# A change to a kernel

A Trainium2 kernel in Tile for eight cores. Each change is traced through the code before it is run; then its result is given, and at the end why.

## The inputs

From the reference program:

~~~python
D_MODEL = 1024
BATCH = 1
SEQ = 256
DEPTH = 2
GRID_W = 64
CTX_LEN = 256
MIX_WIDTH = 2 * D_MODEL
SSD_WIDTH = D_MODEL
SSD_HEAD_DIM = 64
SSD_HEADS = SSD_WIDTH // SSD_HEAD_DIM
SSD_GROUPS = 2
SSD_HPG = SSD_HEADS // SSD_GROUPS
SSD_STATE = 128
SSD_CHUNK = 128
CONV_K = 3
CONV_CH = SSD_WIDTH + 2 * SSD_GROUPS * SSD_STATE
GLA_HEADS = 4
GLA_V_WIDTH = MIX_WIDTH - SSD_WIDTH
GLA_K_WIDTH = GLA_V_WIDTH // 2
GLA_DK = GLA_K_WIDTH // GLA_HEADS
GLA_DV = GLA_V_WIDTH // GLA_HEADS
GLA_GATE_RANK = 16
GLA_GATE_NORM = 16.0
GLA_CHUNK = 64
D_FF = 4 * D_MODEL
EPS = 1e-6
IN_COLS = (2 * SSD_WIDTH + 2 * SSD_GROUPS * SSD_STATE + 2 * SSD_HEADS
           + 2 * GLA_K_WIDTH + 2 * GLA_V_WIDTH + 2 * GLA_GATE_RANK)
kernel_name = 'hybrid_ssd_gla_prefix_dit_block'
_drawn_inputs = setup_float32
def setup_float32(seed: int = 0) -> dict:
    key = jax.random.key(0)
    ks = jax.random.split(key, 24)
    D = D_MODEL
    f32 = jnp.float32
    def nrm(k, shape, scale):
        return jax.random.normal(k, shape, f32) * scale
    dt0 = jnp.exp(jax.random.uniform(ks[10], (DEPTH, 2, SSD_HEADS), f32)
                  * (math.log(0.1) - math.log(0.001)) + math.log(0.001))
    return {
        'x': nrm(ks[0], (BATCH, SEQ, D), 1.0),
        'c': nrm(ks[1], (BATCH, D), 1.0),
        'ctx': nrm(ks[2], (BATCH, CTX_LEN, D), 1.0),
        'c_ctx': nrm(ks[3], (D,), 1.0),
        'w_ada': nrm(ks[4], (DEPTH, D, 6 * D), 0.5 * D ** -0.5),
        'b_ada': nrm(ks[5], (DEPTH, 6 * D), 0.02),
        'norm1_g': 1.0 + nrm(ks[6], (DEPTH, D), 0.02),
        'w_in': nrm(ks[7], (DEPTH, D, IN_COLS), D ** -0.5),
        'conv_w': nrm(ks[8], (DEPTH, CONV_K, CONV_K, CONV_CH), 1.0 / CONV_K),
        'conv_b': nrm(ks[9], (DEPTH, CONV_CH), 0.02),
        'dt_bias': dt0 + jnp.log(-jnp.expm1(-dt0)),
        'a_log': jnp.log(jax.random.uniform(ks[11], (DEPTH, 2, SSD_HEADS), f32, minval=1.0, maxval=16.0)),
        'd_skip': 1.0 + nrm(ks[12], (DEPTH, 2, SSD_HEADS), 0.02),
        'ssd_norm_g': 1.0 + nrm(ks[13], (DEPTH, SSD_WIDTH), 0.02),
        'gla_w2': nrm(ks[14], (DEPTH, 2, GLA_GATE_RANK, GLA_K_WIDTH), GLA_GATE_RANK ** -0.5),
        'gla_b2': nrm(ks[15], (DEPTH, 2, GLA_K_WIDTH), 0.02),
        'gla_norm_g': 1.0 + nrm(ks[16], (DEPTH, GLA_DV), 0.02),
        'w_out': nrm(ks[17], (DEPTH, MIX_WIDTH, D), MIX_WIDTH ** -0.5),
        'norm2_g': 1.0 + nrm(ks[18], (DEPTH, D), 0.02),
        'w_ff1': nrm(ks[19], (DEPTH, D, D_FF), D ** -0.5),
        'w_ff2': nrm(ks[20], (DEPTH, D_FF, D), D_FF ** -0.5),
        'final_norm_g': 1.0 + nrm(ks[21], (D,), 0.02),
    }
def setup_float32(seed=0):
    import zlib
    import numpy as np
    out = dict(_drawn_inputs(seed))
    spreads = {}
    factors = {'norm1_g': 4.978,
     'conv_b': 26.261,
     'd_skip': 200.0,
     'ssd_norm_g': 52.018,
     'gla_b2': 8.0,
     'gla_norm_g': 26.95,
     'norm2_g': 12.348,
     'final_norm_g': 20.732}
    for name, (base, spread) in spreads.items():
        noise = np.random.default_rng([zlib.crc32(name.encode()), seed]).standard_normal(out[name].shape)
        drawn = base * np.exp(spread * noise) if base else spread * noise
        out[name] = __import__('jax').numpy.asarray(drawn.astype(out[name].dtype))
    for name, factor in factors.items():
        out[name] = (out[name] * factor).astype(out[name].dtype)
    return out
def setup_inputs():
    return {k: jnp.asarray(v).astype(jnp.bfloat16) for k, v in setup_float32(0).items()}
~~~

## The kernel

This version passes the check below. Parts that the changes do not touch are left out, as marked.

~~~python
import numpy as np
import ml_dtypes
from concourse import mybir
import concourse.bass as bass
BF = mybir.dt.bfloat16
F32 = mybir.dt.float32
U8 = mybir.dt.uint8
AF = mybir.ActivationFunctionType
OP = mybir.AluOpType
AX = mybir.AxisListType
G8 = [list(range(8))]
EPS = 1e-6
# ... lines 13 to 28 left out
def _consts():
# ... lines 30 to 44 left out
    cb = np.concatenate([ms.reshape(128, 128), rm, im] + [q.astype(np.float32) for q in sq], axis=1).astype(ml_dtypes.bfloat16)
# ... lines 46 to 48 left out
    same = (ii // 64) == (jj // 64)
# ... lines 50 to 54 left out
        self.eng, self.key, self.strict, self.pin, self.last = eng, key, strict, pin, None
# ... lines 56 to 64 left out
def bc(ap, axis, n):
    a = ap.unsqueeze(axis)
    s = list(a.shape)
    s[axis] = n
    return a.broadcast_to(s)
def kernel(tc, ins, outs):
    nc = tc.nc
    P_ = nc.gpsimd
# ... lines 73 to 75 left out
        tc.add_manual_dep(a.ins, b.ins.name, NOSYNC, reason=why)
    strict = set()
    V, S_, T_ = Eng(nc.vector, "V", strict, after), Eng(nc.scalar, "S", strict, after), Eng(nc.tensor, "T", strict, after)
# ... lines 79 to 86 left out
    ca, cb, mg = _consts()
# ... lines 88 to 90 left out
    with tc.sbuf_pool(name="per", bufs=1) as per, tc.sbuf_pool(name="wk", bufs=2) as wk, \
# ... lines 92 to 94 left out
        cur = {"s": 0}
        OWN = ("raw", "xbc", "qd", "em", "ug", "pay", "rec", "Hb", "Sb")
        def WT(shape, dt, name):
            nb = int(np.prod(shape[1:])) * (4 if dt == F32 else 2)
            if name.startswith(OWN):
                return wk.tile(shape, dt, name=name, tag=name, bufs=1)
            if nb <= 512:
                return wk.tile(shape, dt, name=name, tag=name, bufs=2)
            tag, b = ("k1", 6) if nb <= 1024 else ("k2", 4) if nb <= 2048 else ("k4", 2)
            tag += str(cur["s"])
            return wk.tile(shape, dt, name=name, tag=tag, bufs=b)
        def PS(name, dt=F32, small=False, shape=(128, 512), s=None):
            if "alt" in cur:
                cur["alt"] = s = 1 - cur["alt"]
            tag, b = ("ps0", 4) if small or (cur["s"] if s is None else s) == 0 else ("ps1", 4)
            return pp.tile(list(shape), dt, name=name, tag=tag, bufs=b)
# ... lines 111 to 119 left out
        def hold(i, prev):
            tc.add_manual_dep(i.ins, prev.ins.name, SYNC, reason="paced load")
# ... lines 122 to 160 left out
        P_.dma_start(out=rows1[0:96, :], in_=ins["b_ada"][:, :].rearrange("l (k p) -> (l k) p", p=128))
        P_.dma_start(out=rows1[96:112, :], in_=ins["norm1_g"][:, :].rearrange("l (k p) -> (l k) p", p=128))
        P_.dma_start(out=rows1[112:128, :], in_=ins["norm2_g"][:, :].rearrange("l (k p) -> (l k) p", p=128))
# ... lines 164 to 187 left out
        def load_win(l, names, held=None):
            src = ins["w_in"][l, :, :].rearrange("(k p) n -> p k n", p=128)
            for n in names:
                if n == "dt":
                    for d in range(2):
                        j = paced(Y_.dma_start(out=wdt[l][:, :, d, :], in_=src[:, :, bass.ds(pid * 2 + 2560 + 16 * d, 2)],
                                              allow_slow_non_contiguous=True))
                        if held:
                            hold(j, held)
                    continue
                if n == "ga":
                    j = paced(Y_.dma_start(out=wga[l][:], in_=src[:, :, 5664:5696]))
                else:
                    if n in ("B", "C"):
                        off = (pid // 4) * 128 + SEC[n]
                    elif n in ("q", "k"):
                        off = (pid // 2) * 128 + SEC[n]
                    else:
                        off = pid * 128 + SEC[n]
                    for q in range(l):
                        paced(Y_.dma_start(out=win[l][IDX[n]][:, 4 * q:4 * q + 4, :], in_=src[:, 4 * q:4 * q + 4, bass.ds(off, 128)]))
                    j = paced(Y_.dma_start(out=win[l][IDX[n]][:, 4 * l:8, :], in_=src[:, 4 * l:8, bass.ds(off, 128)]))
                if held:
                    hold(j, held)
        wout = []
        wf1, wf2 = [], []
        def load_wout(l, part=(0, 1), held=None):
            if len(wout) == l:
                wout.append([PT([128, 8, 1024], BF, f"wout{j}") for j in range(2)])
            for j in part:
                for q in range(8):
                    i = paced(Y_.dma_start(out=wout[l][j][:, q, :], in_=ins["w_out"][l, j * 1024 + q * 128:j * 1024 + (q + 1) * 128, :]))
                    if held:
                        hold(i, held)
        def load_f1(l, held=None):
# ... lines 223 to 228 left out
        def load_f2(l, held=None):
# ... lines 230 to 245 left out
        def alltoall(pairs, stream):
            with tc.collective(replica_groups=G8, shared_outs=[d for d, _ in pairs], sems=1, stream=stream) as cc:
                (rs,) = cc.sems
                inc = 0
                for d, sr in pairs:
                    inc += cc.remote_dma_broadcast_einops(d, sr, remote_sem=rs, rearrange="R p S f -> S p R f")
# ... lines 252 to 258 left out
        def alltoall2(dsts, srcs, stream):
            with tc.collective(replica_groups=G8, shared_outs=[d[:] for d in dsts], sems=2, stream=stream) as cc:
                incs = [cc.remote_dma_broadcast_einops(d[:], sr[:], remote_sem=rs, rearrange="R p S f -> S p R f")
# ... lines 262 to 264 left out
        def transp(rows, n, name, dt=F32):
            ps = PS("psT", BF, shape=(128, 128))
# ... lines 267 to 287 left out
        def TA(out, in_, func, **kw):
            kind = KIND[func]
            if tab["kind"] != kind:
                ld = nc.scalar.preload_act_table_set(SETN[kind])
                for f in tab["ops"]:
                    after(ld, f, "act table phase")
                if tab["load"] is not None:
                    after(ld, tab["load"], "act table phase")
                tab.update(kind=kind, load=ld, ops=[])
            i = S_.activation(out=out, in_=in_, func=func, **kw)
            after(i, tab["load"], "act table phase")
            tab["ops"].append(i)
            return i
        wsrc = PT([128, 512], BF, "wsrc")
        V.memset(wsrc[:], 0.0)
        def warm(n):
            ps = PS("warm")
            for _ in range(n):
                T_.matmul(ps[:], wsrc[:, 0:128], wsrc[:], start=True, stop=True, skip_group_check=True)
# ... lines 307 to 310 left out
        V.tensor_scalar(out=cmx[:], in0=csr[:], scalar1=-80.0, scalar2=None, op0=OP.max)
        cex = PT([128, 2], F32, "cex")
        TA(out=cex[:], in_=cmx[:], func=AF.Exp, scale=-1.0)
        cln = PT([128, 2], F32, "cln")
        TA(out=cln[:], in_=cex[:], func=AF.Ln, bias=oned[:])
        csg = PT([128, 2], F32, "csg")
        TA(out=csg[:], in_=cln[:], func=AF.Exp, scale=-1.0)
        V.tensor_tensor(out=cs[:], in0=csr[:], in1=csg[:], op=OP.mult)
        def ada_mm(ps, off, l, part, behind=None):
# ... lines 320 to 329 left out
        V.scalar_tensor_tensor(out=xsq[:], in0=xt[:], scalar=1.0, in1=xt[:], op0=OP.mult, op1=OP.mult, accum_out=xss[:])
        xln = PT([64, 1], F32, "xln")
        TA(out=xln[:], in_=xss[:], func=AF.Ln, scale=1.0 / 1024, bias=epsd[0:64, :])
        xrs = PT([64, 1], F32, "xrs")
        TA(out=xrs[:], in_=xln[:], func=AF.Exp, scale=-0.5)
        anegf = PT([128, 8], F32, "anegf")
        TA(out=anegf[:], in_=pbr[:, 1, :], func=AF.Exp)
# ... lines 337 to 339 left out
        V.tensor_scalar(out=xh[:], in0=xt[:], scalar1=xrs[:], scalar2=None, op0=OP.mult)
# ... lines 341 to 363 left out
        def ada_ex(ps, n, key, mid=None, behind=None):
# ... lines 365 to 375 left out
            def fin(l, part, off, stage=None):
# ... lines 377 to 386 left out
        def mkG(l, which):
            base = 96 + 16 * which + 8 * l
            ch = 1 if which == 0 else 4
            t = PT([128, 8, 2], F32, f"G{l}{which}")
            t1 = PT([128, 8, 2], F32, f"Gt{l}{which}")
            V.tensor_scalar(out=t1[:], in0=mod[l][:, ch, :, :], scalar1=1.0, scalar2=None, op0=OP.add)
            V.tensor_tensor(out=t[:], in0=t1[:], in1=bc(p1[:, base:base + 8], 2, 2), op=OP.mult)
            gsc[l, which] = t
# ... lines 395 to 406 left out
        p2 = transp(rows2, 38, "p2")
# ... lines 408 to 432 left out
        V.tensor_scalar(out=nb2[:], in0=p2[:, 34:38], scalar1=-1.0, scalar2=None, op0=OP.mult)
# ... lines 434 to 436 left out
        def rms_sq(s, eng="S"):
# ... lines 438 to 444 left out
        def rms_rs(sq):
            ps = PS("psn")
            for k in range(8):
                mm(ps, ps[:, 0:32], omean[0], sq[:, k, :], k == 0, k == 7)
            ln = WT([128, 32], F32, "nln")
            TA(out=ln[:], in_=ps[:, 0:32], func=AF.Ln, bias=epsd[:])
            rs = WT([128, 32], F32, "nrs")
            TA(out=rs[:], in_=ln[:], func=AF.Exp, scale=-0.5)
            return rs
        def norm_hg(s, l, which, eng="S"):
            cur["s"] = s
            if eng == "V":
                sq = rms_sq(s, eng)
            hg = WT([128, 8, 32], F32, "nhg")
            V.tensor_tensor(out=hg[:], in0=hres[s][:], in1=bc(gsc[l, which][:, :, 1 - s], 2, 32), op=OP.mult)
            return sq if eng == "V" else rms_sq(s), hg
        def norm_mod(s, l, which, sqhg, warmup=0, split=False):
            cur["s"] = s
            si = 1 - s
            sq, hg = sqhg
            rs = rms_rs(sq)
            warm(warmup)
            sh = mod[l][:, 0 if which == 0 else 3, :, si]
            h2 = WT([128, 8, 32], F32, "nh2")
            V.tensor_tensor(out=h2[:], in0=hg[:], in1=bc(rs[:], 1, 8), op=OP.mult)
            u = WT([128, 8 * 32], BF, "nu")
            V.tensor_tensor(out=u[:].rearrange("p (k t) -> p k t", k=8), in0=h2[:], in1=bc(sh, 2, 32), op=OP.add)
            if split:
                ugs = [WT([128, 4, 256], BF, "fu%d%d" % (s, q)) for q in range(2)]
                allgather2(ugs, [u[:, 128 * q:128 * q + 128] for q in range(2)], "R p (k t) -> S p k (R t)", s, dict(k=4))
                return ugs
            ug = WT([128, 8, 256], BF, "ug%d" % s)
            allgather(ug, u, "R p (k t) -> S p k (R t)", s, dict(k=8))
# ... lines 478 to 480 left out
        def steps(gen, n=100):
            s0 = cur["s"]
            for _ in range(n):
                if next(gen, "end") == "end":
                    break
            cur["s"] = s0
        TAPS = {0: [4, 3, 5], 1: [4, 0, 1, 2, 3, 5, 6, 7, 8]}
        def proj(l, ug, name, ps, off):
            o = ps[:, off:off + 256]
            for k in range(8):
                mm(ps, o, win[l][IDX[name]][:, k, :], kview(ug, k), k == 0, k == 7)
        class Conv:
# ... lines 493 to 497 left out
            def proj(a, n, eng):
                cur["s"] = a.s
                t = IDX[n]
                ps = PS("psraw")
                proj(a.l, a.ug, n, ps, 0)
                f = S_.copy if eng == "S" else V.tensor_copy
                a.first = f(out=a.raw[:, t, :], in_=ps[:, 0:256])
            def conv(a, n):
                cur["s"] = a.s
                t = IDX[n]
                ps = PS("pscv")
# ... lines 509 to 512 left out
                ov = ps[:, 0:256].rearrange("p (r c) -> p r c", r=nr)
                for i, tap in enumerate(taps):
                    dr, dc = tap // 3 - 1, tap % 3 - 1
                    r0, r1 = max(0, -dr), nr - max(0, dr)
                    c0, c1 = max(0, -dc), ncol - max(0, dc)
                    mm(ps, ov[:, r0:r1, c0:c1], diag[a.l][:, t, tap, :],
                       iv[:, r0 + dr:r1 + dr, c0 + dc:c1 + dc], i == 0, i == len(taps) - 1)
                a.cv[n] = ps
            def silu(a, n):
# ... lines 522 to 533 stand in the diff
        def phaseG(l, s, ug, g):
            cur["s"] = s
            psd = PS("psdt")
            for m in range(2):
                for k in range(8):
                    mm(psd, psd[:, m * 4:m * 4 + 4], ug[:, k, m * 128:(m + 1) * 128],
                       wdt[l][:, k, :, :].rearrange("p d h -> p (d h)"), m == 0 and k == 0, m == 1 and k == 7)
            psg = PS("psga")
# ... lines 542 to 547 left out
            V.tensor_tensor(out=dtr[:], in0=psd[:, 0:8].rearrange("p (m d h) -> p d m h", m=2, d=2),
                            in1=bc(pbr[:, 0, 4 * l:4 * l + 4].rearrange("p (d h) -> p d h", d=2), 2, 2), op=OP.add)
            dt = WT([128, 2, 2, 2], F32, "dt")
            TA(out=dt[:], in_=dtr[:], func=AF.Softplus)
            mdt = WT([128, 2, 4, 64], BF, "mdt")
            P_.tensor_tensor(out=mdt[:], in0=bc(msk, 2, 4), in1=bc(dt[:].rearrange("p d m h -> p d (m h)"), 3, 64), op=OP.mult)
            gab = WT([32, 256], BF, "gab")
            S_.copy(out=gab[:], in_=psg[0:32, 0:256])
            psl = PS("psla")
# ... lines 557 to 559 left out
            for d in range(2):
                TA(out=la[:, d, :], in_=psl[:, d * 256:(d + 1) * 256], func=AF.Softplus, scale=-1.0,
                   bias=nb2[:, 2 * l + d:2 * l + d + 1])
            g["dt"] = dt, mdt
            yield
            cur["s"] = s
            bcu = WT([128, 2, 256], F32, "bcu")
            V.tensor_tensor_scan(out=bcu[:, 0, :], data0=rm, data1=la[:, 0, :], initial=0.0, op0=OP.mult, op1=OP.add)
            V.tensor_tensor_scan(out=bcu[:, 1, ::-1], data0=rm, data1=la[:, 1, ::-1], initial=0.0, op0=OP.mult, op1=OP.add)
            g["bcu"] = bcu
        CS = {0: [0, 1, 2, 3], 1: [3, 2, 1, 0]}
        class Mix:
            def __init__(b, l, s, ug, A, G, full, prev=None):
                b.l, b.s, b.ug, b.A, b.G, b.full, b.prev = l, s, ug, A, G, full, prev
                b.nst = 4 if s == 0 else 3
            def k(b):
                cur["s"] = b.s
                psk = PS("psk")
                proj(b.l, b.ug, "k", psk, 0)
                b.psk = psk
            def kcopy(b):
                cur["s"] = b.s
                b.kt = WT([128, 256], BF, "kt")
                S_.copy(out=b.kt[:], in_=b.psk[:, 0:256])
            def q(b):
# ... lines 585 to 592 stand in the diff
                proj(b.l, b.ug, "k", psk, 0)
                proj(b.l, b.ug, "q", psk, 256)
                kqt = WT([128, 2, 256], BF, "kq")
                S_.copy(out=kqt[:].rearrange("p a t -> p (a t)"), in_=psk[:])
                b.kt, b.qt = kqt[:, 0, :], kqt[:, 1, :]
            def v(b, eng="S"):
                cur["s"] = b.s
                psv = PS("psv")
                for m in range(2):
                    for k in range(8):
                        mm(psv, psv[:, m * 128:(m + 1) * 128], b.ug[:, k, m * 128:(m + 1) * 128],
                           win[b.l][IDX["v"]][:, k, :], k == 0, k == 7)
                b.vp = WT([128, 2, 128], BF, "vp")
                (S_.copy if eng == "S" else V.tensor_copy)(out=b.vp[:], in_=psv[:, 0:256].rearrange("p (m n) -> p m n", m=2))
            def cols(b):
                b.cols1()
                b.cols2()
            def cols1(b):
                cur["s"] = b.s
                dt, b.mdt = b.G["dt"]
# ... lines 613 to 615 left out
                V.tensor_tensor(out=adt[:], in0=dt[:], in1=bc(aneg[:, 4 * b.l:4 * b.l + 4].rearrange("p (d h) -> p d h", d=2), 2, 2),
# ... lines 617 to 620 left out
                psc = PS("psc")
# ... lines 622 to 632 left out
                if b.full:
# ... lines 634 to 637 left out
                    for x, e in ((0, V), (1, P_)):
                        e.tensor_tensor(out=b.R[:, x, :, :], in0=bc(im, 1, 8), in1=bc(b.chl[:, x, :], 2, 64), op=OP.mult)
            def cols2(b):
                cur["s"] = b.s
                b.bcu = b.G["bcu"]
                b.bl = WT([128, 2, 4], F32, "bl")
# ... lines 644 to 649 stand in the diff
                                 in1=b.bcu[:].rearrange("p d (c i) -> p (d c) i", i=64), op=OP.subtract)
            def diff(b):
                cur["s"] = b.s
                psD = PS("psD")
                for x in range(2):
                    mm(psD, psD[:], sqf[:, 2, :], b.R[:, x, :, :].rearrange("p a i -> p (a i)"), x == 0, False)
                for x in range(2):
                    mm(psD, psD[:].rearrange("p (a i) -> p a i", a=8), nid[:], bc(b.chl[:, x, :], 2, 64), False, x == 1)
                b.psD = psD
            def exps(b):
                b.exps_a()
                b.exps_m()
            def exps_a(b):
                cur["s"] = b.s
                wst0 = WT([128, 8], F32, "wst0")
                TA(out=wst0[:], in_=b.dif[:], func=AF.Exp)
                b.dec = WT([128, 2, 2, 2, 2], F32, "dec")
                TA(out=b.dec[:].rearrange("p c d m h -> p (c d m h)"), in_=b.cc[:, 16:32], func=AF.Exp)
                b.gdec = WT([128, 2, 4], F32, "gdec")
                TA(out=b.gdec[:], in_=b.bl[:], func=AF.Exp, scale=-1.0 / 16)
                b.wst = WT([128, 8], F32, "wst")
                V.tensor_tensor(out=b.wst[:], in0=wst0[:], in1=b.dt[:].rearrange("p d m h -> p (d m h)"), op=OP.mult)
                b.wb = WT([128, 2, 4, 64], BF, "wb")
                P_.tensor_copy(out=b.wb[:].rearrange("p d a q -> p (d a) q"), in_=bc(b.wst[:], 2, 64))
                if b.full:
                    b.F = WT([128, 8], F32, "Fc")
                    TA(out=b.F[:], in_=b.cc[:, 0:8], func=AF.Exp)
# ... lines 677 to 683 stand in the diff
                    b.D = WT([128, 8, 64], F32, "D")
# ... lines 685 to 696 stand in the diff
                for d in range(2):
                    for m in range(2):
                        T_.transpose(pskt[:, (d * 2 + m) * 128:(d * 2 + m + 1) * 128], b.ke[:, d, m * 128:(m + 1) * 128], ident)
                keT = WT([128, 2, 2, 128], BF, "keT")
                (S_.copy if eng == "S" else V.tensor_copy)(out=keT[:].rearrange("p d m n -> p (d m n)"), in_=pskt[:])
                b.keT = keT
            def gupd(b):
                cur["s"] = b.s
                keT = b.keT
                b.psu = [PS("psu%d" % c2) for c2 in range(2)]
                for c2 in range(2):
                    sl = slice(64 * c2, 64 * c2 + 64)
                    for d in range(2):
# ... lines 710 to 738 stand in the diff
                for d in range(2):
                    for m in range(2):
                        sl = slice(m * 128, (m + 1) * 128)
                        mm(psat, psat[:, (d * 2 + m) * 128:(d * 2 + m + 1) * 128], b.ki[:, d, sl], b.qd[:, d, sl], True, True)
                b.attm = attms[b.s]
                V.copy_predicated(out=b.attm[:], mask=bc(mgl, 2, 2), data=psat[:].rearrange("p (d m i) -> p d m i", d=2, m=2))
            def tok(b, eng="S"):
                cur["s"] = b.s
                act = b.A.act
                psx = PS("psxb", BF)
                for t in range(2):
                    for m in range(2):
                        T_.transpose(psx[:, (2 * t + m) * 128:(2 * t + m + 1) * 128], act[:, t, m * 128:(m + 1) * 128], ident)
                b.xb = WT([128, 2, 2, 128], BF, "xb")
                (S_.copy if eng == "S" else V.tensor_copy)(out=b.xb[:].rearrange("p a m n -> p (a m n)"), in_=psx[:])
# ... lines 754 to 760 stand in the diff
                for c2 in range(2):
                    sl = slice(64 * c2, 64 * c2 + 64)
                    for m in range(2):
                        c = 2 * m + c2
# ... lines 765 to 771 stand in the diff
                b.pss = [PS("psst%d" % c2) for c2 in range(2)]
                for c2 in range(2):
                    sl = slice(64 * c2, 64 * c2 + 64)
                    for d in range(2):
                        for m in range(2):
                            if 2 * m + c2 in CS[d][:b.nst]:
                                mm(b.pss[c2], b.pss[c2][:, (2 * d + m) * 128:(2 * d + m + 1) * 128], b.xb[sl, 1, m, :],
                                   b.xw[sl, d, 2 * m:2 * m + 2, :].rearrange("p h q -> p (h q)"), True, True)
            def rec(b):
                cur["s"] = b.s
                Hc, b.entry, b.fin = {}, {0: {}, 1: {}}, {}
                for d in range(2):
                    Hc[d], b.entry[d][CS[d][0]] = b.prev.fin[d] if b.prev else (None, zst)
                for i in range(b.nst):
                    for d in range(2):
# ... lines 787 to 794 stand in the diff
                            for h in range(2):
# ... lines 796 to 808 stand in the diff
                b.psyo = PS("psyo")
                yo = b.psyo[:].rearrange("p (d m n) -> p d m n", d=2, m=2)
                for c2 in range(2):
                    sl = slice(64 * c2, 64 * c2 + 64)
                    for d in range(2):
                        for m in range(2):
                            c = 2 * m + c2
                            mm(b.psyo, yo[sl, d, m, :], CT[:, c * 64:(c + 1) * 64], b.entry[d][c][:], True, True)
                b.tt = WT([128, 2, 2, 128], BF, "yt")
                V.tensor_tensor(out=b.tt[:].rearrange("p d m (h q) -> p (d m h) q", h=2),
                                in0=b.psyo[:].rearrange("p (a q) -> p a q", a=8), in1=bc(b.F[:], 2, 64), op=OP.mult)
            def y0(b):
                cur["s"] = b.s
                xsT = b.A.act[:, 0, :]
                b.psy = [PS("psy%d" % c2) for c2 in range(2)]
                for c2 in range(2):
                    mm(b.psy[c2], b.psy[c2][:, 0:128].rearrange("p (m i) -> p m i", m=2), dskd[b.l][:],
                       xsT.rearrange("p (m c i) -> p m c i", m=2, c=2)[:, :, c2, :], True, False)
                for c2 in range(2):
                    sl = slice(64 * c2, 64 * c2 + 64)
                    for h in range(2):
                        hs = slice(64 * h, 64 * h + 64)
                        for m in range(2):
                            for d in range(2):
                                mm(b.psy[c2], b.psy[c2][hs, m * 64:(m + 1) * 64], b.xb[sl, 0, m, hs], b.M[sl, d, 2 * m + h, :], False, False)
            def y1(b):
                cur["s"] = b.s
                for c2 in range(2):
                    sl = slice(64 * c2, 64 * c2 + 64)
                    for m in range(2):
                        for d in range(2):
                            if b.entry[d][2 * m + c2] is not zst:
                                mm(b.psy[c2], b.psy[c2][:, m * 64:(m + 1) * 64], b.tt[sl, d, m, :], ident[sl, sl], False, False)
                pay = b.A.pay
                for c2 in range(2):
                    zv = pay[:, :, 0, :].rearrange("p (m c e) t -> p m c e t", m=2, c=2)[:, :, c2, :, :]
                    V.tensor_tensor(out=zv, in0=b.psy[c2][:, 0:128].rearrange("p (m e t) -> p m e t", m=2, e=2), in1=zv, op=OP.mult)
            def o(b):
                cur["s"] = b.s
                pay = b.A.pay
                pso = PS("pso")
# ... lines 850 to 854 left out
                inter = [(d, c) for d in range(2) for c in CS[d] if b.gentry[d].get(c) is not None]
                for n_, (d, c) in enumerate(inter):
                    mm(pso, pso[:, c * 64:(c + 1) * 64], b.gentry[d][c][:], b.qd[:, d, c * 64:(c + 1) * 64], False, n_ == len(inter) - 1)
                S_.copy(out=pay[:, :, 1, :], in_=pso[:, 0:256].rearrange("p (r t) -> p r t", r=8))
            def send(b):
                cur["s"] = b.s
                pay = b.A.pay
                b.got = WT([128, 8, 3, 32], BF, "rec%d" % b.s)
                alltoall([(b.got[:].rearrange("p r a t -> p r (a t)"), pay[:].rearrange("p r a t -> p r (a t)"))], b.s)
        def outproj(l, s, rec, eng="S"):
            cur["s"] = s
            si = 1 - s
            ysq = WT([128, 8, 2, 32], BF, "osq")
            if eng == "S":
                S_.activation(out=ysq[:], in_=rec[:, :, 0:2, :], func=AF.Square)
            else:
                V.tensor_tensor(out=ysq[:], in0=rec[:, :, 0:2, :], in1=rec[:, :, 0:2, :], op=OP.mult)
# ... lines 872 to 880 stand in the diff
            psA = PS("psoA")
            def ssd(ct):
                cur["s"] = s
                for g in range(2):
                    for r in range(4 * g, 4 * g + 4):
                        mm(psA, psA[:, (g * 8 + ct) * 32:(g * 8 + ct + 1) * 32], wout[l][0][:, r, ct * 128:(ct + 1) * 128], hg[:, 0, r, :],
# ... lines 887 to 891 left out
            pst = PS("psos")
# ... lines 893 to 898 left out
            TA(out=lns[:], in_=pv, func=AF.Ln, bias=epsd[:])
            rs = WT([128, 6, 32], F32, "ors")
            TA(out=rs[:], in_=lns[:], func=AF.Exp, scale=-0.5)
# ... lines 902 to 908 left out
            def m_hn():
                V.tensor_tensor(out=hn[:].rearrange("p (g s) t -> p g s t", g=4),
                                in0=hg[:, 1, :, :].rearrange("p (g s) t -> p g s t", g=4), in1=bc(rs[:, 2:6, :], 2, 2), op=OP.mult)
            def m_ta():
                V.tensor_tensor(out=ta[:], in0=psA[:].rearrange("p (g k t) -> p g k t", g=2, k=8), in1=bc(rs[:, 0:2, :], 2, 8), op=OP.mult)
            for f in (m_ta, m_hn) if eng == "V" else (m_hn, m_ta):
# ... lines 915 to 917 left out
            gate = bc(mod[l][:, 2, :, si], 2, 32)
# ... lines 919 to 922 left out
            ps = PS("psop")
            for ct in range(8):
                yield
                cur["s"] = s
                for r in range(8):
                    mm(ps, ps[:, ct * 32:(ct + 1) * 32], wout[l][1][:, r, ct * 128:(ct + 1) * 128], hn[:, r, :], r == 0, r == 7)
# ... lines 929 to 931 left out
            V.tensor_tensor(out=tmp[:], in0=ps[:, 0:256].rearrange("p (k t) -> p k t", k=8), in1=gate, op=OP.mult)
            V.tensor_tensor(out=hres[s][:], in0=tb[:], in1=tmp[:], op=OP.add)
        class Ffn:
# ... lines 935 to 941 left out
            def up(f, ct, ks=range(8)):
                cur["s"] = f.s
                if ks[0] == 0:
                    f.pf[ct] = PS("psf1")
                for k in ks:
                    mm(f.pf[ct], f.pf[ct][:, 0:256], wf1[f.l][:, k, ct * 128:(ct + 1) * 128], kview(f.u2, k), k == 0, k == 7)
                if ks[-1] == 7:
                    rl = WT([128, 256], BF, "rl")
                    S_.activation(out=rl[:], in_=f.pf[ct][:, 0:256], func=AF.Relu)
                    f.last = V.tensor_tensor(out=f.hid[:, ct, :], in0=rl[:], in1=f.pf[ct][:, 0:256], op=OP.mult)
            def down(f, c2, ks=range(4)):
                cur["s"] = f.s
                if f.snds is None:
# ... lines 955 to 964 left out
                if ks[-1] == 3:
                    for ci in range(2):
# ... lines 967 to 972 left out
                        else:
                            f.last = V.tensor_scalar(out=o, in0=i_, scalar1=g_, scalar2=None, op0=OP.mult)
# ... lines 975 to 981 left out
            def fin(f):
                cur["s"] = f.s
                ps, w = PS("psrs"), f.w
                for q in range(f.nsp):
                    for r in range(8):
                        mm(ps, ps[:, w * q:w * q + w], ident, f.rcvs[q][:, r, :], r == 0, r == 7)
                V.tensor_tensor(out=hres[f.s][:], in0=ps[:, 0:256].rearrange("p (k t) -> p k t", k=8), in1=hres[f.s][:], op=OP.add)
# ... lines 989 to 1001 left out
        a0, a1 = [Conv(0, s, ug[s]) for s in range(2)]
        b0 = Mix(0, 0, ug[0], a0, G0[0], True)
        b1 = Mix(0, 1, ug[1], a1, G0[1], True, b0)
        strict.update("TY")
        pace["n"] = 3
        load_wout(0)
# ... lines 1008 to 1012 left out
        steps(gG[0], 1)
        steps(gG[1], 1)
        b0.kq()
        steps(gG[0])
        steps(gG[1])
        b0.v()
        b0.cols()
        b1.cols()
        b1.kq()
        b1.v()
        a0.proj("xs", "S")
        b0.diff()
        a0.proj("B", "S")
        b1.diff()
        a0.proj("C", "S")
        b0.exps()
        b1.exps()
        b0.gstates()
        a1.proj("xs", "S")
        b0.gupd()
        b0.gatt()
        b0.grec()
        for n in ("xs", "B", "C"):
            a0.conv(n)
            a0.silu(n)
        a1.proj("B", "S")
        b0.tok()
        b0.cb()
        a0.zr()
        b0.states()
        b0.rec()
        a1.proj("C", "S")
        psa = PS("psada", small=True)
        ada_mm(psa, 0, 0, 1)
        ada0 = ada_ex(psa, 64, "b", behind=b0.pool)
        a1.conv("xs")
        a1.silu("xs")
        a1.conv("B")
# ... lines 1051 to 1084 stand in the diff
        sh = norm_hg(0, 0, 1)
        psa = PS("psada", small=True)
        ada_mm(psa, 0, 1, 0)
        g1 = outproj(0, 1, b1.got)
        steps(g1, 1)
        u2c = norm_mod(0, 0, 1, sh)
        steps(g1, 1)
        ada_mm(psa, 32, 1, 1)
        ada1 = ada_ex(psa, 96, "c", behind=b1.pool)
        steps(g1)
# ... lines 1095 to 1106 left out
        steps(dg, 2)
        fc.down(2)
        steps(dg, 1)
# ... lines 1110 to 1112 left out
        mkG(1, 0)
        ada1(1, 1, 32)
        mkG(1, 1)
        for ct in range(3):
            fl.up(ct)
        fc.fin()
# ... lines 1119 to 1121 left out
        for c2 in range(4):
            fl.down(c2)
            steps(dg, 1 + c2 % 2)
        fl.send()
        steps(dg)
# ... lines 1127 to 1129 left out
        bC = Mix(1, 0, ugc, aC, Gc, False)
        steps(gC, 1)
        bC.k()
        steps(gC, 1)
        bC.kcopy()
        bC.cols1()
        fl.fin()
        sh = norm_hg(1, 1, 0, "V")
        steps(gC)
        bC.cols2()
        bC.v("S")
        ugl = norm_mod(1, 1, 0, sh)
        aC.proj("xs", "V")
        aC.proj("B", "V")
        bC.exps()
        aC.conv("xs")
        aC.conv("B")
# ... lines 1147 to 1197 stand in the diff
        steps(outproj(1, 1, bL.got))
        warm(4)
        f = Ffn(1, 1, norm_mod(1, 1, 1, norm_hg(1, 1, 1), 7, True))
        for h in range(2):
            for ct in range(4):
                f.up(ct, range(4 * h, 4 * h + 4))
# ... lines 1204 to 1210 left out
        warm(6)
        f.fin()
        sq = WT([128, 8, 4, 32], BF, "fsq")
        S_.activation(out=sq[:, :, 0:2, :], in_=bc(hres[1][:], 2, 2), func=AF.Square)
        V.tensor_tensor(out=sq[:, :, 2:4, :], in0=bc(hres[1][:], 2, 2), in1=bc(hres[1][:], 2, 2), op=OP.mult)
        hg = WT([128, 8, 32], BF, "nhg")
        V.tensor_tensor(out=hg[:], in0=hres[1][:], in1=bc(p2[:, 0:8], 2, 32), op=OP.mult)
        pst = PS("psft")
        for k in range(8):
            mm(pst, pst[:, 0:1], sq[:, k, :, :].rearrange("p q t -> p (q t)"), omean[0][:, 0:1], k == 0, k == 7)
        pso = PS("psfo", BF)
        for k in range(8):
            q = k // 2
            T_.transpose(pso[32 * q:32 * q + 32, (k % 2) * 128:(k % 2) * 128 + 128], hg[:, k, :], ident, tile_position=(0, 32 * q))
        lnf = WT([128, 1], F32, "lnf")
        TA(out=lnf[:], in_=pst[:, 0:1], func=AF.Ln, bias=epsd[:])
        rsf = WT([128, 1], F32, "rsf")
        TA(out=rsf[:], in_=lnf[:], func=AF.Exp, scale=-0.5)
        fo = PT([128, 256], BF, "fo")
        V.tensor_scalar(out=fo[:], in0=pso[:, 0:256], scalar1=rsf[:], scalar2=None, op0=OP.mult)
        fg = PT([128, 8, 256], BF, "fg")
        allgather(fg, fo, "R p f -> S p R f", 1)
# ... lines 1233 to 1235 left out
~~~

## The check

Each version is built for the chip and then run in the instruction-level simulator with its race detector on. The run must end, and the outputs must be finite and agree with the reference within bounds. A version can fail by a data race, a semaphore race, a deadlock, NaN or inf, wrong values, a read of memory that it has not written, or a refusal by the build. The simulator fills memory that was never written with NaN and refuses most reads of bytes that still belong to an earlier tile. Tile gives a tile its slot at its first write; tiles of one tag take their slots in the order in which the code first writes them, while other ready work may be reordered; a deadlock over slots is found when the kernel is built. The race detector takes semaphore waits and drains, with what follows from them, as order. Queue order serves between TensorE's matmuls and transposes, except in the row-tile case below; on another engine it does not order a compute instruction's write after an earlier compute instruction's read, whatever the distance. It also counts as data races, when nothing orders them, two engines on one PSUM bank and 32-partition quadrant, reads included; two matmuls from different row tiles of one tiling mode into one bank and quadrant; and two Pool instructions in which different Q7 cores both read or both write the same 16 partitions, the cores being counted from each operand's start partition. A wait on an engine's compute instruction covers its earlier compute instructions. Most reads of SBUF or PSUM bytes last written under another tensor's name are refused, padding included.

## Change 1, to the kernel above

~~~diff
--- before.py
+++ after.py
@@ -522,12 +522,18 @@
                 cur["s"] = a.s
                 t = IDX[n]
                 TA(out=a.act[:, t, :], in_=a.cv[n][:, 0:256], func=AF.Silu, bias=p2[:, 28 + 2 * t + a.l:29 + 2 * t + a.l])
-            def zr(a, s=None):
+            def zr(a, s=None, act=True):
                 cur["s"] = a.s
                 a.pay = WT([128, 8, 3, 32], BF, "pay%d" % a.s)
                 ps = PS("pszr", s=s)
                 proj(a.l, a.ug, "z", ps, 0)
                 proj(a.l, a.ug, "r", ps, 256)
+                a.pszr = ps
+                if act:
+                    a.zact()
+            def zact(a):
+                cur["s"] = a.s
+                ps = a.pszr
                 TA(out=a.pay[:, :, 0:3:2, :].rearrange("p r a t -> p a r t"),
                    in_=ps[:].rearrange("p (a r t) -> p a r t", a=2, r=8), func=AF.Silu)
         lastG = {}
@@ -585,8 +591,11 @@
                 cur["s"] = b.s
                 psq = PS("psq")
                 proj(b.l, b.ug, "q", psq, 0)
+                b.psq = psq
+            def qcopy(b):
+                cur["s"] = b.s
                 b.qt = WT([128, 256], BF, "qt")
-                S_.copy(out=b.qt[:], in_=psq[:, 0:256])
+                S_.copy(out=b.qt[:], in_=b.psq[:, 0:256])
             def kq(b):
                 cur["s"] = b.s
                 psk = PS("pskq")
@@ -644,6 +653,10 @@
                 bcu4 = b.bcu[:].rearrange("p d (c i) -> p d c i", i=64)
                 V.tensor_copy(out=b.bl[:, 0, :], in_=bcu4[:, 0, :, 63])
                 V.tensor_copy(out=b.bl[:, 1, :], in_=bcu4[:, 1, :, 0])
+                if not b.full:
+                    b.nbl = WT([128, 2, 4], F32, "nbl")
+                    V.tensor_scalar(out=b.nbl[:], in0=b.bl[:], scalar1=-1.0 / 16, scalar2=None, op0=OP.mult)
+                    return
                 b.dd = WT([128, 2, 256], F32, "gdd")
                 P_.tensor_tensor(out=b.dd[:].rearrange("p d (c i) -> p (d c) i", i=64),
                                  in0=bc(b.bl[:].rearrange("p d c -> p (d c)"), 2, 64),
@@ -677,7 +690,13 @@
                     b.ki = WT([128, 2, 256], BF, "gei")
                     TA(out=b.ki[:], in_=b.bcu[:], func=AF.Exp, scale=1.0 / 16)
                 b.ke = WT([128, 2, 256], BF, "gee")
-                TA(out=b.ke[:], in_=b.dd[:], func=AF.Exp, scale=-1.0 / 16)
+                if b.full:
+                    TA(out=b.ke[:], in_=b.dd[:], func=AF.Exp, scale=-1.0 / 16)
+                else:
+                    for d in range(2):
+                        for c in range(4):
+                            sl = slice(64 * c, 64 * c + 64)
+                            TA(out=b.ke[:, d, sl], in_=b.bcu[:, d, sl], func=AF.Exp, scale=1.0 / 16, bias=b.nbl[:, d, c:c + 1])
                 if b.full:
                     b.qd = WT([128, 2, 256], BF, "qd%d" % b.s)
                     TA(out=b.qd[:], in_=b.bcu[:], func=AF.Exp, scale=-1.0 / 16, bias=lnq[:])
@@ -685,12 +704,15 @@
                     S_.activation(out=b.D[:].rearrange("p a i -> p (a i)"), in_=b.psD[:], func=AF.Relu, scale=-1.0)
                     b.M = WT([128, 2, 4, 64], BF, "em%d" % b.s)
                     TA(out=b.M[:].rearrange("p d a i -> p (d a) i"), in_=b.D[:], func=AF.Exp, scale=-1.0)
-            def exps_m(b):
-                V.tensor_tensor(out=b.ke[:], in0=bc(b.kt[:], 1, 2), in1=b.ke[:], op=OP.mult)
-                if b.full:
+            def exps_m(b, part=0, eng=None):
+                if part in (0, 1):
+                    V.tensor_tensor(out=b.ke[:], in0=bc(b.kt[:], 1, 2), in1=b.ke[:], op=OP.mult)
+                if b.full and part in (0, 1):
                     V.tensor_tensor(out=b.ki[:], in0=bc(b.kt[:], 1, 2), in1=b.ki[:], op=OP.mult)
+                if b.full and part in (0, 2):
                     V.tensor_tensor(out=b.qd[:], in0=bc(b.qt[:], 1, 2), in1=b.qd[:], op=OP.mult)
-                    V.tensor_tensor(out=b.M[:], in0=b.M[:], in1=b.mdt[:], op=OP.mult)
+                if b.full and part in (0, 3):
+                    (eng or V).tensor_tensor(out=b.M[:], in0=b.M[:], in1=b.mdt[:], op=OP.mult)
             def gstates(b, eng="S"):
                 cur["s"] = b.s
                 pskt = PS("pskt", BF)
@@ -710,29 +732,33 @@
                         for m in range(2):
                             mm(b.psu[c2], b.psu[c2][:, (2 * d + m) * 128:(2 * d + m + 1) * 128], keT[sl, d, m, :], b.vp[sl, m, :],
                                True, True)
-            def grec(b):
-                cur["s"] = b.s
-                Hc, b.gentry, b.gfin = {}, {0: {}, 1: {}}, {}
-                for d in range(2):
-                    Hc[d], b.gentry[d][CS[d][0]] = b.prev.gfin[d] if b.prev else (None, None)
-                for i in range(b.nst):
+            def grec(b, part=0):
+                cur["s"] = b.s
+                if part != 2:
+                    b.gHc, b.gentry, b.gfin = {}, {0: {}, 1: {}}, {}
+                    for d in range(2):
+                        b.gHc[d], b.gentry[d][CS[d][0]] = b.prev.gfin[d] if b.prev else (None, None)
+                for i in range(b.nst) if part == 0 else range(1) if part == 1 else range(1, b.nst):
                     for d in range(2):
                         c = CS[d][i]
                         last = b.s == 0 and i == 3
+                        H = b.gHc[d]
+                        u = b.psu[c % 2][:, (2 * d + c // 2) * 128:(2 * d + c // 2 + 1) * 128]
                         Hn = WT([128, 128], F32, "S%d%d" % (d, last))
-                        u = b.psu[c % 2][:, (2 * d + c // 2) * 128:(2 * d + c // 2 + 1) * 128]
-                        if Hc[d] is None:
+                        if H is None:
                             V.tensor_copy(out=Hn[:], in_=u)
                         else:
-                            V.scalar_tensor_tensor(out=Hn[:], in0=Hc[d][:], scalar=b.gdec[:, d, c:c + 1], in1=u,
+                            V.scalar_tensor_tensor(out=Hn[:], in0=H, scalar=b.gdec[:, d, c:c + 1], in1=u,
                                                    op0=OP.mult, op1=OP.add)
+                        b.gHc[d] = Hn[:]
+                        if not (b.full or last):
+                            continue
                         Hb = WT([128, 128], BF, "Sb%d%d%d" % (d, i, b.s))
                         b.pool = P_.tensor_copy(out=Hb[:], in_=Hn[:])
-                        Hc[d] = Hn
                         if i + 1 < 4:
                             b.gentry[d][CS[d][i + 1]] = Hb
                         if last:
-                            b.gfin[d] = (Hn, Hb)
+                            b.gfin[d] = (Hn[:], Hb)
             def gatt(b):
                 cur["s"] = b.s
                 psat = PS("psat")
@@ -754,7 +780,7 @@
                 b.xw = WT([128, 2, 4, 64], BF, "xw")
                 V.tensor_tensor(out=b.xw[:].rearrange("p d a q -> p d (a q)"), in0=bc(b.xb[:, 0, :, :].rearrange("p m n -> p (m n)"), 1, 2),
                                 in1=b.wb[:].rearrange("p d a q -> p d (a q)"), op=OP.mult)
-            def cb(b):
+            def cb(b, eng=None):
                 cur["s"] = b.s
                 act = b.A.act
                 pscb = PS("pscb")
@@ -765,7 +791,7 @@
                         mm(pscb, pscb[sl, m * 64:(m + 1) * 64], act[:, 1, c * 64:(c + 1) * 64], act[:, 2, c * 64:(c + 1) * 64], True, True)
                 cbs = WT([128, 2, 2, 64], BF, "cbs")
                 S_.copy(out=cbs[:], in_=bc(pscb[:, 0:128].rearrange("p (m i) -> p m i", m=2), 2, 2))
-                V.tensor_tensor(out=b.M[:].rearrange("p d a i -> p d (a i)"), in0=b.M[:].rearrange("p d a i -> p d (a i)"),
+                (eng or V).tensor_tensor(out=b.M[:].rearrange("p d a i -> p d (a i)"), in0=b.M[:].rearrange("p d a i -> p d (a i)"),
                                 in1=bc(cbs[:].rearrange("p m h i -> p (m h i)"), 1, 2), op=OP.mult)
             def states(b):
                 cur["s"] = b.s
@@ -787,8 +813,8 @@
                         c = CS[d][i]
                         H = Hc[d]
                         last = b.s == 0 and i == 3
+                        u = b.pss[c % 2][:, (2 * d + c // 2) * 128:(2 * d + c // 2 + 1) * 128]
                         Hn = WT([128, 128], F32, "H%d%d" % (d, last))
-                        u = b.pss[c % 2][:, (2 * d + c // 2) * 128:(2 * d + c // 2 + 1) * 128]
                         if H is None:
                             V.tensor_copy(out=Hn[:], in_=u)
                         else:
@@ -796,13 +822,15 @@
                                 hs = slice(64 * h, 64 * h + 64)
                                 V.scalar_tensor_tensor(out=Hn[:, hs], in0=H[:, hs], scalar=b.dec[:, c % 2, d, c // 2, h:h + 1],
                                                        in1=u[:, hs], op0=OP.mult, op1=OP.add)
+                        Hc[d] = Hn[:]
+                        if not (b.full or last):
+                            continue
                         Hb = WT([128, 128], BF, "Hb%d%d%d" % (d, i, b.s))
                         b.pool = P_.tensor_copy(out=Hb[:], in_=Hn[:])
-                        Hc[d] = Hn
                         if i + 1 < 4:
                             b.entry[d][CS[d][i + 1]] = Hb
                         if last:
-                            b.fin[d] = (Hn, Hb)
+                            b.fin[d] = (Hn[:], Hb)
             def yo(b):
                 cur["s"] = b.s
                 CT = b.A.act[:, 2, :]
@@ -872,9 +900,10 @@
             hg = WT([128, 2, 8, 32], BF, "ohg")
             V.tensor_tensor(out=hg[:, 0, :, :], in0=rec[:, :, 0, :], in1=bc(p2[:, 8 + 8 * l:16 + 8 * l], 2, 32), op=OP.mult)
             og = WT([128, 8, 32], BF, "oog")
-            V.tensor_tensor(out=og[:], in0=rec[:, :, 1, :], in1=rec[:, :, 2, :], op=OP.mult)
+            W = P_ if eng == "V" else V
+            W.tensor_tensor(out=og[:], in0=rec[:, :, 1, :], in1=rec[:, :, 2, :], op=OP.mult)
             for h in range(2):
-                V.tensor_scalar(out=hg[:, 1, h::2, :], in0=og[:, h::2, :], scalar1=p2[:, 24 + 2 * l + h:25 + 2 * l + h],
+                W.tensor_scalar(out=hg[:, 1, h::2, :], in0=og[:, h::2, :], scalar1=p2[:, 24 + 2 * l + h:25 + 2 * l + h],
                                 scalar2=None, op0=OP.mult)
             yield
             cur["s"] = s
@@ -1051,34 +1080,36 @@
         a1.silu("B")
         b0.y0()
         b0.yo()
+        strict.update("VS")
         b1.gstates()
         a1.conv("C")
         a1.silu("C")
+        ada0(0, 1, 0, 0)
         b0.y1()
         b0.o()
         b0.send()
         win_alloc(1)
-        load_win(1, ("dt", "ga", "k", "v", "xs", "B", "q", "C", "z", "r"))
+        load_win(1, ("dt", "ga", "k", "v", "xs", "B", "q", "C"))
+        b1.tok()
+        ada0(0, 1, 0, 1)
+        mkG(0, 1)
         b1.gupd()
+        b1.cb(P_)
+        b1.states()
+        a1.zr(act=False)
+        b1.rec()
         b1.gatt()
-        b1.grec()
-        a1.zr()
-        strict.update("VS")
         g0 = outproj(0, 0, b0.got, "V")
-        steps(g0, 1)
-        b1.tok()
-        b1.cb()
-        steps(g0, 1)
-        b1.states()
-        b1.rec()
-        ada0(0, 1, 0, 0)
-        steps(g0, 8)
+        a1.zact()
+        steps(g0, 2)
         b1.y0()
         b1.yo()
+        b1.grec()
         steps(g0, 1)
+        steps(g0, 7)
+        b1.y1()
+        steps(g0, 2)
         b1.o()
-        b1.y1()
-        ada0(0, 1, 0, 1)
         b1.send()
         steps(g0)
         mkG(0, 1)
@@ -1147,51 +1178,56 @@
         bC.gstates("V")
         aC.silu("xs")
         aC.silu("B")
-        warm(2)
+        bC.gupd()
+        bC.tok("V")
+        warm(1)
         aL, gL = Conv(1, 1, ugl), phaseG(1, 1, ugl, Gl)
         bL = Mix(1, 1, ugl, aL, Gl, True, bC)
         steps(gL, 1)
-        bL.k()
+        bC.states()
         steps(gL, 1)
-        load_wout(1, (0, 1), S_.last)
+        load_win(1, ("z", "r"), S_.last)
+        load_wout(1)
         load_f1(1)
         load_f2(1)
+        bL.cols1()
+        bL.k()
         bL.kcopy()
-        bL.cols1()
-        bC.gupd()
-        bC.tok("V")
-        aL.proj("xs", "V")
         steps(gL)
         bL.cols2()
+        bC.grec()
+        aL.proj("xs", "V")
         aL.proj("B", "V")
-        bC.states()
-        bL.q()
         bL.diff()
-        bC.grec()
+        bC.rec()
+        bL.exps_a()
+        bL.exps_m(3, P_)
+        bL.v("S")
         aL.conv("xs")
         aL.conv("B")
-        bL.exps_a()
-        bC.rec()
-        aL.proj("C", "V")
         aL.silu("xs")
         aL.silu("B")
-        bL.v("V")
-        bL.exps_m()
+        bL.exps_m(1)
+        bL.q()
         bL.tok()
-        bL.gstates()
+        bL.gstates("S")
+        bL.qcopy()
+        aL.proj("C", "S")
+        bL.exps_m(2)
+        bL.states()
+        bL.gupd()
+        bL.rec()
         aL.conv("C")
         aL.silu("C")
-        bL.states()
-        bL.gupd()
-        bL.gatt()
-        bL.rec()
-        bL.cb()
-        bL.grec()
+        bL.cb(P_)
+        bL.grec(1)
         aL.zr()
         bL.yo()
+        bL.grec(2)
+        bL.gatt()
         bL.y0()
+        bL.y1()
         bL.o()
-        bL.y1()
         del cur["alt"]
         bL.send()
         warm(5)
~~~

### Trace

1. Hunk by hunk.
   - `zr` gains `act`, with the Silu moved to `zact`; it touches `pszr` (a PS bank) and `pay`.
   - `q` splits into `q` and `qcopy`, touching `psq`.
   - `cols2`: a non-full Mix builds `nbl` [128,2,4] F32 and returns before `gdd`.
   - `exps_a`: non-full `ke` comes from eight activations with bias `nbl`. `exps_m` gains `part` and `eng`.
   - `grec` gains `part` and keeps its state in `b.gHc`; it touches `psu0`/`psu1`. Non-full bf16 copies are skipped except the last.
   - `cb` gains `eng`. `rec` stores `Hn[:]` and skips the same copies.
   - `outproj`: `og` and `hg[:,1]` go to Pool when `eng == "V"`.
   - First-layer order: `strict.update("VS")`, `ada0`, `mkG(0, 1)`, `b1.tok`, `cb`, `states`, `rec` and `zr` move earlier. `b1.grec` moves after `b1.yo`. Loads "z" and "r" move to layer 1.
   - Last-layer order is rearranged in the same manner.

2. Non-full `ke`. Does the new formula agree? Before: `exp(-dd/16)` with `dd = bl - bcu`, so exp(bcu/16 - bl/16). After: scale 1/16 on `bcu[:, d, sl]` with bias `nbl[:, d, c]` = -bl/16. At d=0,c=0 the slice is 0:64; at d=1,c=3 it is 192:256, matching `bl[:, d, c]` from `bcu4`. The values are the same. `nbl` is written in `bC.cols2()`, which precedes `bC.exps()`. The ScalarE page allows a [128,1] pointer bias, so the operand is legal.

3. `exps_m`. With `part=0` all four products run as before. For `bL` the calls are 3, 1, 2: part 3 covers `M`, part 1 covers `ke` and `ki`, part 2 covers `qd`. `b.qt` is needed only by part 2, and `bL.qcopy()` stands before `bL.exps_m(2)`. `ke` is ready before `bL.gstates("S")`. `M` and `mdt` are SBUF tiles from WT, so Pool may take them; `cbs` is likewise an SBUF copy of `pscb`. No Pool operand is in PSUM there.

4. `outproj` on Pool. `rec` is `got`, an SBUF tile; `og` and `hg` are WT tiles. `p2` comes from `transp`, whose end is left out; its result's memory cannot be read off here.

5. State handles. `Hc[d] = Hn[:]` is later indexed `H[:, hs]`, an AP slice. `gfin` and `fin` carry `Hn[:]`, and their readers use them as `H`. For `bC`, s=0 and nst=4, so i=3 is `last` and both the copy and `fin` are made; `b.prev.gfin[d]` exists when `bL.grec(1)` starts, because `bC.grec()` precedes it. `entry` values for i=0..2 of `bC` are missing, but only `yo`, `y1` and `o` read them, and `bC` calls none.

6. `mkG(0, 1)` now runs twice, since the trailing context line stays. Both compute the same values; `gsc[0, 1]` ends as the second tile, and its first printed reader, `norm_hg(0, 0, 1)`, comes after both. The cost is 64 bytes per tile at most. PT is left out, so its handling of a repeated name cannot be settled.

7. PSUM slots for stream 1 in the first layer. `PS` gives tag `ps1`, 4 buffers, when `cur["s"]` is 1, "alt" is not set and neither `small` nor `s` is passed. The printed lines start with `cur = {"s": 0}`; where "alt" is set is left out, and the only removal is `del cur["alt"]` in the last layer. Stream-1 tiles in code order after `b1.gstates()`:
   - `a1.conv("C")`: `pscv`, released by the silu.
   - `b1.tok()`: `psxb`, released by its S copy.
   - `b1.gupd()`: `psu0`, `psu1`. Their only readers are in `grec`. Live: 2.
   - `b1.cb(P_)`: `pscb`, released by `S_.copy`. Live: 2.
   - `b1.states()`: `psst0`, `psst1`. Live: 4.
   - `a1.zr(act=False)`: `pszr`, a fifth tile.

8. Does `pszr` hang? TensorE waits for `psst0` or `psst1`, released by `b1.rec()`. Those V operations stand after `zr` in the text, but need `psst`, already issued on TensorE, plus `dec` and the earlier state `H`. No V operation ahead of them reads `pszr`. So V drains `rec` and the slots come free. Live afterwards: `psu0`, `psu1`, `pszr`.

9. `b1.gatt()`: `psat` takes the fourth slot and `V.copy_predicated` frees it. `a1.zact()` on ScalarE frees `pszr`. `steps(g0, 2)` works under s=0, hence `ps0`. Live in `ps1`: `psu0`, `psu1`.

10. `b1.y0()`: `b.psy = [PS("psy%d" % c2) for c2 in range(2)]` takes the two free slots. Their last readers are the V products into `pay` in `b1.y1()`, two `steps` calls later. Live: `psu0`, `psu1`, `psy0`, `psy1`, which is 4 of 4.

11. `b1.yo()`: `b.psyo = PS("psyo")` needs a fifth slot at its first matmul. Who can release one?
    - `psu0`/`psu1`: the reads in `b1.grec()`, on V, which now comes after `b1.yo()`.
    - `psy0`/`psy1`: the reads in `b1.y1()`, on V, later still.

    `b1.yo()` itself issues `V.tensor_tensor(out=b.tt..., in0=b.psyo[:]...)` before either. Could V run `grec` ahead of that product? `strict.update("VS")` now stands before `b1.gstates()`, and V is built as `Eng(nc.vector, "V", strict, after)` with a `last` field; the body is left out, but key, strict set and `after` (a dependency) mean that a strict engine keeps code order. Printed lines from there to this point never clear the set.

12. The cycle: the `psyo` matmul waits for a `ps1` slot; the slot waits for `grec` or `y1` on V; those wait in V order behind the `tt` product; the product reads `psyo`. In the earlier code `b1.grec()` ran before `zr` and `y0`, so `psu` was gone and `psyo` was only the third live tile. The counterpart `b0.yo()` is safe, since `b0.grec()` precedes its `y0`.

13. Remaining place, last layer: `bL.yo()` comes before `bL.grec(2)`, with `psu` held, but `bL.y0()` comes after, so live tiles there are `psu0`, `psu1` and `psyo` plus transients. With "alt" they spread over two tags. No fifth tile in one tag shows there.

14. Weighing. Steps 2, 3 and 5 close as equal in value and legal. Step 6 rests on an unseen helper. Step 12 follows from the printed slot counts and order, and holds on every schedule if V keeps code order; it would be met while the kernel is scheduled, before any simulation. The forecast is a deadlock over `ps1` slots at `psyo` in `b1.yo()`, found at build. The remaining doubt is the left-out body of `Eng` and where "alt" is set.

Verdict before the run: it deadlocks (chance of passing: 6 in 100).

### Result

The version deadlocked.

~~~text
concourse.bass_interp.DeadlockException: Deadlock detected!
Tile psyo_1211 (needed by I-1212, InstMatmult from kernel.py::59) is waiting for a slot of tag 'ps1' of pool 'ps' (bufs=4); all of that tag's slots are held by psu0_1085, psu1_1086, psy0_1191, psy1_1192.
If the tiles on a line above must be live at the same time, raise bufs= for their tag or give some of them another tag.
Core 0, ins I-1213, InstMatmult from kernel.py::59 deadlocked waiting for instruction I-1212, InstMatmult from kernel.py::59 to start in instruction I-1213
Core 0, ins I-1214, InstMatmult from kernel.py::59 deadlocked waiting for instruction I-1213, InstMatmult from kernel.py::59 to start in instruction I-1214
Core 0, ins I-1216, InstMatmult from kernel.py::59 deadlocked waiting for instruction I-1215, InstMatmult from concourse/kernels/
~~~

## Trying a fix

Steps 10 to 12 found this fault: `psyo_1211` is the fifth `ps1` tile, behind `psu0_1085`, `psu1_1086`, `psy0_1191` and `psy1_1192`, with `bufs=4`. The repair must supply a slot before `psyo`; putting `b1.yo()` before `b1.y0()` does so and keeps `b1.grec()` late.

~~~diff
--- before.py
+++ after.py
@@ -1103,6 +1103,6 @@
         a1.zact()
         steps(g0, 2)
+        b1.yo()
         b1.y0()
-        b1.yo()
         b1.grec()
         steps(g0, 1)
~~~

`psyo` becomes the third live `ps1` tile, and its `tt` product on V needs neither `grec` nor `y1`. `psy0` takes the fourth slot and `psy1` the one that `psyo` gives back; `grec` and `y1` then free all four before `pso`. The last layer's `bC` and `bL` calls show at most three long-lived tiles in a tag. Doubt remains over the left-out allocators, the repeated `mkG(0, 1)`, and races that the deadlock hid. Chance of passing: 77 in 100.

The patched version passed the check.

The run confirms that the swap removes the deadlock, and that neither the repeated `mkG(0, 1)` nor the last layer's order fails the check; the patched version was not run on a chip. The patch cures the fault and keeps the late `b1.grec()`. It gives up an overlap: the first write of `psy1` now waits for the `tt` product on V. `b0` keeps `y0` before `yo` safely, its `grec` being earlier.

## Why change 1 failed

By the rule under The check, a tile gets its slot at its first write, and tiles of one tag are first written in code order. A slot comes free only after the last use of the tile that holds it. A fifth tile therefore cannot start while the operations that would free a slot stand behind its own reader on an engine that keeps code order. That V keeps it rests on the left-out body of `Eng`; the run agrees, since `grec` did not overtake.

Before the change, `b1.grec()` stood ahead of `b1.y0()` and protected these lines: the `psu` slots came back before the `psy` tiles asked for theirs.

On a chip. The build stops while the instructions are being ordered, so no program exists and nothing reaches a chip.

The trace in hindsight. The forecast was right, and by the real cause; steps 10 to 12 decided it and hold.

Step 1 is loose where it lists `mkG(0, 1)` and `zr` among the calls that move earlier: a second `mkG(0, 1)` is added while the old one stays, as step 6 says, and `zr` now stands ahead of `gatt` and `grec` but behind `tok`, `cb` and `states`.

Step 12 rested on the left-out body of `Eng`, and step 7 on where "alt" is set. The result settles that "alt" was not set there, since `psu0` and `psu1`, asked for one right after the other, both held `ps1`.

Steps 4 and 6 rested on the left-out end of `transp` and on `PT`; the patched version keeps both edits and passed, so neither stops it. Step 13's last-layer order also stands in the patched version. Step 8 ruled out a hang at `pszr`, and none occurred: `psst0` and `psst1` are not among the holders.

To carry over. When a change delays the last use of tiles, in PSUM or in SBUF, behind other work on an in-order engine, recount the live tiles of that tag at each later first write, and ask whether the operation that frees a slot stands behind one that needs the new tile.
